# A change to a kernel

A Trainium2 kernel in Tile for eight cores. Each change is traced through the code before it is run; then its result is given, and at the end why.

## The inputs

From the reference program:

~~~python
D_MODEL = 1024
BATCH = 1
SEQ = 512
DEPTH = 2
N_MIXERS = 2
N_A_LAYERS = (DEPTH + 1) // 2
N_B_LAYERS = DEPTH // 2
D_FF = 2816
CHUNK = 128
A_INNER = D_MODEL
A_GROUPS = 8
A_GROUP_DIM = A_INNER // A_GROUPS
B_HEADS = 16
B_HEAD_DIM = D_MODEL // B_HEADS
Q_BLOCK = 128
RMS_EPS = 1e-6
LN_EPS = 1e-5
kernel_name = "hybrid_gmlp_stickbreak_macaron"
_drawn_inputs = setup_float32
def setup_float32(seed: int = 0) -> dict:
    key = jax.random.key(0)
    ks = jax.random.split(key, 16)
    f32 = jnp.float32
    def dense(k, shape, fan_in):
        return jax.random.normal(k, shape, f32) * (fan_in ** -0.5)
    x = jax.random.normal(ks[0], (BATCH, SEQ, D_MODEL), f32)
    norm_pre = 1.0 + 0.05 * jax.random.normal(ks[1], (DEPTH, 3, D_MODEL), f32)
    norm_post = 1.0 + 0.05 * jax.random.normal(ks[2], (DEPTH, 3, D_MODEL), f32)
    ffn_w_gate = dense(ks[3], (DEPTH, 2, D_MODEL, D_FF), D_MODEL)
    ffn_w_up = dense(ks[4], (DEPTH, 2, D_MODEL, D_FF), D_MODEL)
    ffn_w_down = dense(ks[5], (DEPTH, 2, D_FF, D_MODEL), D_FF)
    a_w_in = dense(ks[6], (N_A_LAYERS, D_MODEL, 2 * A_INNER), D_MODEL)
    a_ln_g = 1.0 + 0.05 * jax.random.normal(ks[7], (N_A_LAYERS, A_INNER), f32)
    a_w_s = dense(ks[8], (N_A_LAYERS, A_GROUPS, CHUNK, CHUNK), CHUNK)
    a_b_s = 1.0 + 0.1 * jax.random.normal(ks[9], (N_A_LAYERS, A_GROUPS, CHUNK), f32)
    a_w_out = dense(ks[10], (N_A_LAYERS, A_INNER, D_MODEL), A_INNER)
    b_w_qkv = dense(ks[11], (N_B_LAYERS, D_MODEL, 3 * D_MODEL), D_MODEL)
    b_w_o = dense(ks[12], (N_B_LAYERS, D_MODEL, D_MODEL), D_MODEL)
    return {"x": x, "norm_pre": norm_pre, "norm_post": norm_post,
            "ffn_w_gate": ffn_w_gate, "ffn_w_up": ffn_w_up, "ffn_w_down": ffn_w_down,
            "a_w_in": a_w_in, "a_ln_g": a_ln_g, "a_w_s": a_w_s, "a_b_s": a_b_s,
            "a_w_out": a_w_out, "b_w_qkv": b_w_qkv, "b_w_o": b_w_o}
def setup_float32(seed=0):
    import zlib
    import numpy as np
    out = dict(_drawn_inputs(seed))
    spreads = {}
    factors = {}
    for name, (base, spread) in spreads.items():
        noise = np.random.default_rng([zlib.crc32(name.encode()), seed]).standard_normal(out[name].shape)
        drawn = base * np.exp(spread * noise) if base else spread * noise
        out[name] = __import__('jax').numpy.asarray(drawn.astype(out[name].dtype))
    for name, factor in factors.items():
        out[name] = (out[name] * factor).astype(out[name].dtype)
    return out
def setup_inputs():
    return {k: jnp.asarray(v).astype(jnp.bfloat16) for k, v in setup_float32(0).items()}
~~~

## The kernel

This version passes the check below.

~~~python
import heapq
from contextlib import ExitStack
import ml_dtypes
import numpy as np
from concourse import bass, mybir
ALL = ("core_a", "core_b", "hbm")
BF = mybir.dt.bfloat16
F32 = mybir.dt.float32
I32 = mybir.dt.int32
ACT = mybir.ActivationFunctionType
ALU = mybir.AluOpType
MAGIC = float(0x5F370000)
C0, C1, C2 = 1.8800034, -1.2589496, 0.37894249
G8 = [list(range(8))]
def input_shard_spec():
    return {
        "ffn_w_gate": (None, None, None, ALL),
        "ffn_w_up": (None, None, None, ALL),
        "ffn_w_down": (None, None, ALL, None),
        "a_ln_g": (None, ALL),
        "a_w_s": (None, ALL, None, None),
        "a_b_s": (None, ALL, None),
        "a_w_out": (None, ALL, None),
        "b_w_o": (None, ALL, None),
    }
PE, AC, DV, PL = "pe", "ac", "dv", "pl"
LAT = {PE: 200, AC: 165, DV: 130, PL: 130}
DMA_LEAD, DMA_TAIL = 350, 200
ACT_SWITCH = 1283
def cdve(n):
    return 69 + n / 0.96
def cact(n):
    return 52 + n / 1.2
def cpe(k, n):
    return k * max(27.0, n / 1.94)
class Slot:
    def __init__(self, res):
        self.res, self.idx, self.left = res, None, 0
class Task:
    __slots__ = ("eng", "dur", "fn", "succ", "ndep", "lat", "acq", "rel", "prio", "ready", "fset", "seq", "end", "start", "name", "dma", "pred")
class Sched:
    def __init__(self, units):
        self.tasks, self.units, self.level = [], units, 0.0
    def add(self, eng, dur, fn, deps=(), lat=None, acq=(), rel=(), ready=0.0, fset=None, name="", dma=0):
        t = Task()
        t.dma, t.pred = dma, [d for d in deps if d is not None]
        t.eng, t.dur, t.fn, t.lat, t.fset, t.name = eng, dur, fn, LAT[eng] if lat is None else lat, fset, name
        t.acq, t.rel, t.ready, t.succ, t.ndep, t.prio = list(acq), list(rel), ready, [], 0, self.level
        t.seq = len(self.tasks)
        for d in deps:
            if d is not None:
                d.succ.append(t)
                t.ndep += 1
        for r in t.rel:
            r.left += 1
        self.tasks.append(t)
        return t
    def run(self):
        free = {r: list(range(n)) for r, n in self.units.items()}
        busy = dict.fromkeys((PE, AC, DV, PL), 0.0)
        loaded, dma_free = None, 0.0
        wait = {e: [] for e in busy}
        events = []
        n = 0
        def push(time, kind, payload):
            nonlocal n
            heapq.heappush(events, (time, n, kind, payload))
            n += 1
        for t in self.tasks:
            if t.ndep == 0:
                push(t.ready, 0, t)
        for e in busy:
            push(0.0, 2, e)
        order = []
        while events:
            now = events[0][0]
            while events and events[0][0] <= now:
                _, _, kind, p = heapq.heappop(events)
                if kind == 0:
                    heapq.heappush(wait[p.eng], (-p.prio, p.seq, p))
                elif kind == 1:
                    free[p.res].append(p.idx)
            for e in busy:
                if busy[e] > now:
                    continue
                held, pick = [], None
                while wait[e]:
                    item = heapq.heappop(wait[e])
                    need = {}
                    for sl in item[2].acq:
                        need[sl.res] = need.get(sl.res, 0) + 1
                    if all(len(free[r]) >= k for r, k in need.items()):
                        pick = item[2]
                        break
                    held.append(item)
                for item in held:
                    heapq.heappush(wait[e], item)
                if pick is None:
                    continue
                for sl in pick.acq:
                    sl.idx = free[sl.res].pop(0)
                dur = pick.dur
                if pick.fset and pick.fset != loaded:
                    dur += ACT_SWITCH
                    loaded = pick.fset
                pick.start, pick.end = now, now + dur
                busy[e] = pick.end
                if pick.dma:
                    dma_free = max(pick.end + (DMA_LEAD if e == PL else 1100), dma_free) + pick.dma
                    pick.lat = dma_free + DMA_TAIL - pick.end
                order.append(pick)
                push(pick.end, 2, e)
                for sl in pick.rel:
                    sl.left -= 1
                    if sl.left == 0:
                        push(pick.end + pick.lat, 1, sl)
                for s in pick.succ:
                    s.ndep -= 1
                    s.ready = max(s.ready, pick.end + (0 if s.eng == pick.eng == PE else pick.lat))
                    if s.ndep == 0:
                        push(s.ready, 0, s)
        assert len(order) == len(self.tasks), "schedule is stuck"
        self.order = order
        return max(t.end for t in order)
    def fill(self, make, res, least=500.0, unit=131.0):
        taken = []
        for t in self.order:
            for sl in t.acq:
                if sl.res == res:
                    taken.append([t.start, sl])
        spans = []
        for start, sl in taken:
            end = max(t.end + t.lat for t in self.tasks if sl in t.rel)
            spans.append((start, end))
        out, last = [], 0.0
        for t in self.order:
            if t.eng == PE:
                gap = t.start - last
                if gap > least and not any(a < t.start and b > last for a, b in spans):
                    n = int((gap - 200) / unit)
                    if n > 0:
                        out.append(make(n))
                last = t.end
            out.append(t.fn)
        self.calls = out
    def emit(self):
        for fn in self.calls:
            fn()
class K:
    def __init__(self, tc, ins, outs, es):
        self.tc, self.ins, self.out, self.es = tc, ins, outs[0], es
        self.nc = tc.nc
        P = lambda name, bufs=1: es.enter_context(tc.sbuf_pool(name=name, bufs=bufs))
        self.wp = P("weights")
        self.wk = P("work")
        pp = es.enter_context(tc.psum_pool(name="ps", bufs=1))
        bank = lambda name: pp.tile([128, 512], F32, name=name)
        self.banks = {
            "g": [bank("g0"), bank("g1")],
            "u": [bank("u0")],
            "d": [bank("d0"), bank("d1")],
            "t": [bank("t0")],
            "s": [bank("s0"), bank("s1")],
        }
        self.S = Sched({r: len(b) for r, b in self.banks.items()})
        self.xt = [self.wp.tile([128, 1024], BF, name=f"xt{c}") for c in range(4)]
        self.recv = [self.wp.tile([128, 1024], BF, name=f"recv{c}") for c in range(4)]
        self.sta = [self.wp.tile([128, 48], F32, name=f"sta{c}") for c in range(4)]
        self.turn = [0] * 4
        self.uid = 0
    def ps(self, slot, n, dt=F32, p=128):
        b = self.banks[slot.res][slot.idx][:]
        if dt != F32:
            b = b.bitcast(dt)
        return b[0:p, 0:n]
    def sb(self, shape, dt, name, bufs=4):
        box = []
        def get():
            if not box:
                box.append(self.wk.tile(shape, dt, name=name, bufs=bufs))
            return box[0]
        return get
    def consts(self):
        nc, wp = self.nc, self.wp
        g = nc.gpsimd
        v = nc.vector
        self.zero = wp.tile([128, 256], BF, name="zero")
        v.memset(self.zero[:], 0.0)
        onesf = wp.tile([128, 128], F32, name="onesf")
        v.memset(onesf[:], 1.0)
        identf = wp.tile([128, 128], F32, name="identf")
        g.affine_select(identf[:], onesf[:], pattern=[[-1, 128]], compare_op=ALU.is_equal, fill=0.0, base=0, channel_multiplier=1)
        self.ident = wp.tile([128, 128], BF, name="ident")
        v.tensor_copy(self.ident[:], identf[:])
        self.sel = wp.tile([128, 16], BF, name="sel")
        with nc.allow_low_precision("0/1 values"):
            v.tensor_reduce(self.sel[:], identf[:].rearrange("p (a r) -> p r a", r=16), mybir.AxisListType.X, ALU.add)
        self.avg = wp.tile([128, 128], BF, name="avg")
        v.memset(self.avg[:], 1.0 / 1024.0)
        self.onesf = onesf
        hi = float(np.float32(1e-6).astype(ml_dtypes.bfloat16))
        lo = float(np.float32(1e-6 - hi).astype(ml_dtypes.bfloat16))
        self.eps = wp.tile([2, 128], BF, name="eps")
        v.memset(self.eps[:], lo)
        v.memset(self.eps[0:1, :], hi)
        self.one2 = wp.tile([2, 16], BF, name="one2")
        v.memset(self.one2[:], 1.0)
        self.mhalf = wp.tile([128, 1], F32, name="mhalf")
        v.memset(self.mhalf[:], -0.5)
    def late_consts(self):
        nc, wp = self.nc, self.wp
        g = nc.gpsimd
        onesb = wp.tile([128, 128], BF, name="onesb")
        g.memset(onesb[:], 1.0)
        self.trilT = wp.tile([128, 128], BF, name="trilT")
        g.affine_select(self.trilT[:], onesb[:], pattern=[[1, 128]], compare_op=ALU.is_ge, fill=0.0, base=0, channel_multiplier=-1)
        zz = wp.tile([128, 128], BF, name="zz")
        g.memset(zz[:], 0.0)
        self.caus = wp.tile([128, 128], BF, name="caus")
        g.affine_select(self.caus[:], zz[:], pattern=[[-1, 128]], compare_op=ALU.is_gt, fill=-30000.0, base=0, channel_multiplier=1)
    def w_tiles(self):
        wp, nc = self.wp, self.nc
        self.wg, self.wu, self.wd = [], [], []
        for f in range(4):
            a = wp.tile([128, 8, 384], BF, name=f"wg{f}")
            b = wp.tile([128, 8, 384], BF, name=f"wu{f}")
            for t in (a, b):
                nc.vector.memset(t[:, :, 352:384], 0.0)
            self.wg.append(a)
            self.wu.append(b)
            self.wd.append(wp.tile([128, 3, 1024], BF, name=f"wd{f}"))
    def ffn_pieces(self, f):
        ins = self.ins
        l, j = f // 2, f % 2
        out = []
        def up(t, src, k0, k1):
            return lambda e: e.dma_start(out=t[:, k0:k1, 0:352], in_=src[k0 * 128:k1 * 128, :].rearrange("(k p) f -> p k f", p=128))
        for t, k in ((self.wg[f], "ffn_w_gate"), (self.wu[f], "ffn_w_up")):
            out += [up(t, ins[k][l, j], k0, k0 + 2) for k0 in range(0, 8, 2)]
        d = ins["ffn_w_down"][l, j]
        for i, n in enumerate((128, 128, 96)):
            out.append(lambda e, i=i, n=n: e.dma_start(out=self.wd[f][0:n, i, :], in_=d[i * 128:i * 128 + n, :]))
        return out
    def g_pieces(self, pid):
        ins, wp = self.ins, self.wp
        self.win = wp.tile([128, 8, 256], BF, name="win")
        self.wsr = wp.tile([128, 128], BF, name="wsr")
        self.bsb = wp.tile([128, 128], BF, name="bsb")
        self.lng = wp.tile([128, 1], BF, name="lng")
        self.wout = wp.tile([128, 1024], BF, name="wout")
        w = ins["a_w_in"][0]
        return [
            lambda e: e.dma_start(out=self.win[:, :, 128:256], in_=w[:, bass.ds(pid * 128 + 1024, 128)].rearrange("(k p) f -> p k f", p=128)),
            lambda e: e.dma_start(out=self.win[:, :, 0:128], in_=w[:, bass.ds(pid * 128, 128)].rearrange("(k p) f -> p k f", p=128)),
            lambda e: e.dma_start(out=self.wsr[:], in_=ins["a_w_s"][0, 0]),
            lambda e: e.dma_start(out=self.bsb[:], in_=ins["a_b_s"][0, 0:1, :].broadcast_to([128, 128])),
            lambda e: e.dma_start(out=self.lng[:], in_=ins["a_ln_g"][0].rearrange("(p o) -> p o", o=1)),
            lambda e: e.dma_start(out=self.wout[:], in_=ins["a_w_out"][0]),
        ]
    def a_pieces(self, pid):
        ins, wp = self.ins, self.wp
        self.wqkv = wp.tile([128, 8, 384], BF, name="wqkv")
        self.wo = wp.tile([128, 1024], BF, name="wo")
        w = ins["b_w_qkv"][0]
        out = []
        for i in range(3):
            for k0 in (0, 4):
                out.append(lambda e, i=i, k0=k0: e.dma_start(
                    out=self.wqkv[:, k0:k0 + 4, i * 128:(i + 1) * 128],
                    in_=w[k0 * 128:k0 * 128 + 512, bass.ds(pid * 128 + i * 1024, 128)].rearrange("(k p) f -> p k f", p=128)))
        out.append(lambda e: e.dma_start(out=self.wo[:], in_=ins["b_w_o"][0]))
        return out
    def xchg(self, c, dst, src, deps, name, **pat):
        sem = self.cc.sems[2 * c + self.turn[c] % 2]
        self.turn[c] += 1
        def go():
            inc = self.cc.remote_dma_broadcast_einops(dst, src(), remote_sem=sem, **pat)
            self.cc.wait_inc(sem, inc, acquire=[dst])
        return self.S.add(PL, 150, go, deps, name=name, dma=40 if name[0:2] == 'st' else 730)
    def idle(self, n):
        def go():
            for _ in range(n):
                self.nc.tensor.matmul(self.banks["u"][0][:, 0:256], self.zero[:, 0:128], self.zero[:], start=True, stop=True)
        return go
    def rsqrt(self, x, p, dep):
        r = self.sb([p, 1], F32, f"r{p}", 8)
        g = self.nc.gpsimd
        return r, self.S.add(PL, 505, lambda: g.tensor_tensor(r()[:], x()[:], self.mhalf[0:p, :], ALU.pow), [dep], name="pow")
    def rms(self, src, deps, rel, tag):
        nc, S, v = self.nc, self.S, self.nc.vector
        sq = self.sb([128, 8, 16], BF, "sq", 4)
        a = S.add(AC, cact(128), lambda: nc.scalar.activation(sq()[:], src(), ACT.Square), deps, rel=rel, name="sq")
        sl = Slot("s")
        def mm():
            ss = self.ps(sl, 16)
            for kt in range(8):
                nc.tensor.matmul(ss, self.avg[:], sq()[:, kt, :], start=kt == 0, stop=False)
            nc.tensor.matmul(ss, self.eps[:], self.one2[:], start=False, stop=True)
        k = S.add(PE, 300, mm, [a], acq=[sl], name="ss" + tag)
        x = lambda: self.ps(sl, 16)
        y = self.sb([128, 16], F32, "ny", 8)
        t = self.sb([128, 16], F32, "nt", 8)
        w = self.sb([128, 16], F32, "nw", 8)
        k = S.add(DV, 82, lambda: v.tensor_scalar(y()[:].bitcast(I32), x().bitcast(I32), -0.5, MAGIC, ALU.mult, ALU.add), [k], name="n0")
        k = S.add(DV, 85, lambda: v.tensor_tensor(t()[:], y()[:], y()[:], ALU.mult), [k], name="n1")
        k = S.add(DV, 85, lambda: v.tensor_tensor(t()[:], t()[:], x(), ALU.mult), [k], rel=[sl], name="n2")
        k = S.add(DV, 77, lambda: v.tensor_scalar(w()[:], t()[:], C2, C1, ALU.mult, ALU.add), [k], name="n3")
        k = S.add(DV, 85, lambda: v.tensor_tensor(t()[:], w()[:], t()[:], ALU.mult), [k], name="n4")
        k = S.add(DV, 85, lambda: v.scalar_tensor_tensor(y()[:], t()[:], C0, y()[:], ALU.add, ALU.mult), [k], name="n5")
        return (lambda: y()[:].unsqueeze(1).broadcast_to([128, 8, 16])), k
    def post(self, c, n, final=False):
        nc, v, S = self.nc, self.nc.vector, self.S
        recv = self.recv[c]
        T = Slot("t")
        def red():
            f = self.ps(T, 128)
            for kt in range(8):
                nc.tensor.matmul(f[:, kt * 16:(kt + 1) * 16], recv[:, kt * 128:(kt + 1) * 128], self.sel[:], start=True, stop=True)
        a = S.add(PE, 220, red, [self.R[c]], acq=[T], name=f"fT{c}")
        f = lambda: self.ps(T, 128).rearrange("p (k r) -> p k r", k=8)
        fg = self.sb([128, 8, 16], F32, "fg", 4)
        r, k = self.rms(f, [a], [T], f"post{c}")
        b = S.add(DV, cdve(128), lambda: v.tensor_tensor(fg()[:], f(), self.gT[:, 1, n, :].unsqueeze(2).broadcast_to([128, 8, 16]), ALU.mult), [a], rel=[T])
        b = S.add(DV, cdve(128), lambda: v.tensor_tensor(fg()[:], fg()[:], r(), ALU.mult), [k, b])
        h = self.hT[c]
        if final:
            hb = self.sb([128, 8, 16], BF, "hb", 4)
            k = S.add(DV, cdve(128), lambda: v.tensor_tensor(hb()[:], h[:], fg()[:], ALU.add), [b, self.H[c]])
            return hb, k
        self.H[c] = S.add(DV, cdve(128), lambda: v.tensor_tensor(h[:], h[:], fg()[:], ALU.add), [b, self.H[c]])
    def pre(self, c, n):
        nc, v, S = self.nc, self.nc.vector, self.S
        h = self.hT[c]
        r, k = self.rms(lambda: h[:], [self.H[c]], [], f"pre{c}")
        hg = self.sb([128, 8, 16], F32, "hg", 4)
        b = S.add(PL, 411, lambda: nc.gpsimd.tensor_tensor(hg()[:], h[:], self.gT[:, 0, n, :].unsqueeze(2).broadcast_to([128, 8, 16]), ALU.mult), [self.H[c]])
        xn = self.sb([128, 8, 16], BF, "xn", 4)
        k = S.add(DV, cdve(128), lambda: v.tensor_tensor(xn()[:], hg()[:], r(), ALU.mult), [k, b])
        xt = self.xt[c]
        src = lambda: xn()[:].rearrange("p b c -> p (b c)")
        if n in (1, 4):
            self.X[c] = self.xchg(c, xt[:], src, [k], f"ag{c}", repeat="R p (k r) -> S p (k R r)", sizes={"r": 16})
            self.xk[c] = lambda kt: xt[:, kt * 128:(kt + 1) * 128]
        else:
            self.X[c] = self.xchg(c, xt[:], src, [k], f"ag{c}", repeat="R p f -> S p (R f)")
            x4 = xt[:].rearrange("p (a b c) -> p a b c", a=8, b=8)
            self.xk[c] = lambda kt: x4[:, :, kt, :]
    def N(self, c, n):
        self.post(c, n)
        self.pre(c, n + 1)
    def x_load(self, e, c):
        e.dma_start(out=self.xr[c][:], in_=self.ins["x"][0, c * 128:(c + 1) * 128, :])
    def head_loads(self):
        nc, wp, ins = self.nc, self.wp, self.ins
        self.xr = [wp.tile([128, 1024], BF, name=f"xr{c}") for c in range(4)]
        self.gr = wp.tile([96, 128], BF, name="gr")
        sy = nc.sync
        self.x_load(sy, 0)
        for i, k in enumerate(("norm_pre", "norm_post")):
            sy.dma_start(out=self.gr[i * 48:(i + 1) * 48, :], in_=ins[k].rearrange("l n (k p) -> (l n k) p", p=128))
        self.w_tiles()
        p = self.ffn_pieces(0)
        for i, piece in enumerate(p):
            piece(sy)
            if i in (3, 5, 8):
                self.x_load(sy, {3: 1, 5: 2, 8: 3}[i])
        pid = sy.partition_id()
        self.own = wp.tile([64, 1024], BF, name="own")
        for c in range(4):
            sy.dma_start(out=self.own[c * 16:(c + 1) * 16, :], in_=ins["x"][0, bass.ds(pid * 16 + c * 128, 16), :])
        for piece in self.g_pieces(pid):
            piece(sy)
        self.apid = nc.scalar.partition_id()
    def paced_loads(self):
        nc, S = self.nc, self.S
        todo = self.ffn_pieces(1) + self.ffn_pieces(2) + self.a_pieces(self.apid) + self.ffn_pieces(3)
        for i, piece in enumerate(todo):
            S.add(AC, 60, lambda piece=piece: piece(nc.scalar), ready=12000 + 1500 * i, name="load", dma=600)
    def head_tasks(self):
        nc, wp, v, S = self.nc, self.wp, self.nc.vector, self.S
        self.gT = wp.tile([128, 2, 6, 8], F32, name="gT")
        sl = Slot("s")
        def gtr():
            nc.tensor.transpose(self.ps(sl, 96, BF), self.gr[:], self.ident[0:96, 0:96])
        def gcp():
            nc.vector.tensor_copy(self.gT[:].rearrange("p a b c -> p (a b c)"), self.ps(sl, 96, BF))
        def ghalf():
            for n in (0, 2, 3, 5):
                v.tensor_scalar(self.gT[:, 1, n, :], self.gT[:, 1, n, :], 0.5, None, ALU.mult)
        a = S.add(PE, 100, gtr, acq=[sl], ready=2600)
        self.gdep = S.add(DV, cdve(96), gcp, [a], rel=[sl])
        S.add(DV, 4 * 73, ghalf, [self.gdep])
        self.X, self.xk, self.R, self.H = {}, {}, {}, {}
        for c in range(4):
            self.head_chunk(c)
        self.hT = [wp.tile([128, 8, 16], F32, name=f"hT{c}") for c in range(4)]
        T = Slot("t")
        def rmm():
            ps = self.ps(T, 512).rearrange("p (k r) -> p k r", k=8)
            for kt in range(8):
                nc.tensor.matmul(ps[:, kt, :], self.own[:, kt * 128:(kt + 1) * 128], self.ident[0:64, 0:64], start=True, stop=True)
        a = S.add(PE, 8 * 33, rmm, ready=11000, acq=[T])
        for c in range(4):
            self.H[c] = S.add(DV, cdve(128), lambda c=c: v.tensor_copy(self.hT[c][:], self.ps(T, 512).rearrange("p (k r) -> p k r", k=8)[:, :, c * 16:(c + 1) * 16]), [a], rel=[T])
    def head_chunk(self, c):
        nc, v, S = self.nc, self.nc.vector, self.S
        xr, xt = self.xr[c], self.xt[c]
        junk = self.sb([128, 1024], BF, "junk", 2)
        ss = self.sb([128, 2], F32, "hss")
        ms = self.sb([128, 1], F32, "hms")
        xs = self.sb([128, 1024], BF, "xs")
        ready = (2950, 5700, 7600, 9600)[c]
        a = S.add(AC, cact(512) + 93, lambda: nc.scalar.activation(junk()[:, 0:512], xr[:, 0:512], ACT.Square, accum_out=ss()[:, 0:1]), ready=ready)
        b = S.add(DV, 605, lambda: v.scalar_tensor_tensor(junk()[:, 512:1024], xr[:, 512:1024], 1.0, xr[:, 512:1024], ALU.mult, ALU.mult, accum_out=ss()[:, 1:2]), ready=ready)
        a = S.add(DV, 69, lambda: v.tensor_tensor(ms()[:], ss()[:, 0:1], ss()[:, 1:2], ALU.add), [a, b])
        a = S.add(DV, 69, lambda: v.tensor_scalar(ms()[:], ms()[:], 1.0 / 1024.0, 1e-6, ALU.mult, ALU.add), [a])
        r, a = self.rsqrt(ms, 128, a)
        a = S.add(DV, 396, lambda: v.tensor_scalar(xs()[:], xr[:], r()[:, 0:1], None, ALU.mult), [a])
        deps = []
        for hf in range(2):
            sl = Slot("g")
            def tr(hf=hf, sl=sl):
                ps = self.ps(sl, 512, BF)
                for k in range(4):
                    kt = hf * 4 + k
                    nc.tensor.transpose(ps[:, k * 128:(k + 1) * 128], xs()[:, kt * 128:(kt + 1) * 128], self.ident[:])
            b = S.add(PE, cpe(4, 128), tr, [a], acq=[sl])
            if hf == 0:
                def ev(sl=sl):
                    ps = self.ps(sl, 512, BF).rearrange("p (k r) -> p k r", k=4)
                    o = xt[:, 0:512].rearrange("p (k r) -> p k r", k=4)
                    v.tensor_tensor(o, ps, self.gT[:, 0, 0, 0:4].unsqueeze(2).broadcast_to([128, 4, 128]), ALU.mult)
                deps.append(S.add(DV, cdve(512), ev, [b, self.gdep], rel=[sl]))
            else:
                def ev(sl=sl):
                    for k in range(4):
                        nc.scalar.activation(xt[:, 512 + k * 128:640 + k * 128], self.ps(sl, 512, BF)[:, k * 128:(k + 1) * 128], ACT.Copy, scale=self.gT[:, 0, 0, 4 + k:5 + k])
                deps.append(S.add(AC, 4 * cact(128), ev, [b, self.gdep], rel=[sl]))
        self.X[c] = S.add(PL, 0, lambda: None, deps, lat=0)
        self.xk[c] = lambda kt: xt[:, kt * 128:(kt + 1) * 128]
    def F(self, f, c, tanh=False, ready=(0, 0, 0), after=()):
        nc, S, v = self.nc, self.S, self.nc.vector
        xk = self.xk[c]
        X = self.X[c]
        g, u = Slot("g"), Slot("u")
        def mms(w, slot, j):
            def go():
                p = self.ps(slot, 384)
                for kt in range(8):
                    nc.tensor.matmul(p[:, j * 128:(j + 1) * 128], w[:, kt, j * 128:(j + 1) * 128], xk(kt), start=kt == 0, stop=kt == 7)
            return go
        a = None
        for j in range(3):
            a = S.add(PE, cpe(8, 128), mms(self.wg[f], g, j), [X, a], acq=[g] if j == 0 else [], ready=ready[0], name=f"g{f}{c}")
        sg = self.sb([128, 384], BF, "sg")
        if tanh:
            th = self.sb([128, 384], F32, "th", 1)
            s = S.add(AC, cact(384), lambda: nc.scalar.activation(th()[:], self.ps(g, 384), ACT.Tanh, scale=0.5), [a, *after], name="tanh")
            s = S.add(DV, cdve(384), lambda: v.scalar_tensor_tensor(sg()[:], th()[:], 1.0, self.ps(g, 384), ALU.add, ALU.mult), [s], rel=[g])
        else:
            s = S.add(AC, cact(384), lambda: nc.scalar.activation(sg()[:], self.ps(g, 384), ACT.Silu), [a, *after], rel=[g], fset="silu", name="silu")
        self.silu = s
        for j in range(3):
            a = S.add(PE, cpe(8, 128), mms(self.wu[f], u, j), [a], acq=[u] if j == 0 else [], ready=ready[1], name=f"u{f}{c}")
        hm = self.sb([128, 384], BF, "hm")
        if tanh:
            a = S.add(DV, cdve(384), lambda: v.scalar_tensor_tensor(hm()[:], sg()[:], 0.5, self.ps(u, 384), ALU.mult, ALU.mult), [a, s], rel=[u], name="hm")
        else:
            a = S.add(DV, cdve(384), lambda: v.tensor_tensor(hm()[:], sg()[:], self.ps(u, 384), ALU.mult), [a, s], rel=[u], name="hm")
        def down(hf, d):
            def go():
                for j in range(3):
                    k = 96 if j == 2 else 128
                    nc.tensor.matmul(self.ps(d, 512), hm()[0:k, j * 128:(j + 1) * 128], self.wd[f][0:k, j, hf * 512:(hf + 1) * 512], start=j == 0, stop=j == 2)
            return go
        self.scatter(c, down, cpe(3, 512), a, ready[2])
    def scatter(self, c, mm, cost, dep, ready=0.0):
        nc, S = self.nc, self.S
        pt = self.sb([128, 1024], BF, f"pt{c}", 1)
        es = []
        for hf in range(2):
            d = Slot("d")
            dep = S.add(PE, cost, mm(hf, d), [dep], acq=[d], ready=ready, name=f"d{c}")
            es.append(S.add(AC, cact(512), lambda hf=hf, d=d: nc.scalar.copy(pt()[:, hf * 512:(hf + 1) * 512], self.ps(d, 512)), [dep], rel=[d], name=f"pt{c}"))
        self.R[c] = self.xchg(c, self.recv[c][:], lambda: pt()[:], es, f"rs{c}", rearrange="R (S r) f -> S (R r) f")
    def proj_out(self, c, yT, w, dep):
        nc = self.nc
        self.scatter(c, lambda hf, d: lambda: nc.tensor.matmul(self.ps(d, 512), yT()[:], w[:, hf * 512:(hf + 1) * 512], start=True, stop=True), cpe(1, 512), dep)
    def table(self, func, fset, after):
        nc = self.nc
        junk = self.sb([1, 1], F32, "tj", 2)
        return self.S.add(AC, 60, lambda: nc.scalar.activation(junk()[:], self.onesf[0:1, 0:1], func), after, fset=fset, name="table")
    def g_setup(self):
        nc, wp, S = self.nc, self.wp, self.S
        self.wsT = wp.tile([128, 128], BF, name="wsT")
        self.lngf = wp.tile([128, 1], F32, name="lngf")
        sl = Slot("s")
        a = S.add(PE, 80, lambda: nc.tensor.transpose(self.ps(sl, 128, BF), self.wsr[:], self.ident[:]), acq=[sl], ready=17000)
        a = S.add(DV, cdve(128), lambda: nc.vector.tensor_tensor(self.wsT[:], self.ps(sl, 128, BF), self.trilT[:], ALU.mult), [a], rel=[sl])
        self.gset = S.add(DV, 70, lambda: nc.vector.tensor_copy(self.lngf[:], self.lng[:]), [a])
    def G(self, c, after=()):
        nc, v, S = self.nc, self.nc.vector, self.S
        xk, X = self.xk[c], self.X[c]
        gv, gu = Slot("g"), Slot("u")
        def vmm():
            for kt in range(8):
                nc.tensor.matmul(self.ps(gv, 128), xk(kt), self.win[:, kt, 128:256], start=kt == 0, stop=kt == 7)
        def umm():
            for kt in range(8):
                nc.tensor.matmul(self.ps(gu, 128), self.win[:, kt, 0:128], xk(kt), start=kt == 0, stop=kt == 7)
        vg = self.sb([128, 128], F32, "vg", 4)
        ug = self.sb([128, 128], F32, "ug", 4)
        st = self.sb([128, 6], F32, "st", 4)
        a = S.add(PE, cpe(8, 128), vmm, [X], acq=[gv], name=f"v{c}")
        a = S.add(AC, cact(128), lambda: nc.scalar.activation(vg()[:], self.ps(gv, 128), ACT.Gelu), [a, *after], rel=[gv], fset="gelu", name="gelu")
        a = S.add(DV, cdve(128), lambda: v.bn_stats(st()[:], vg()[:]), [a])
        sta = self.sta[c]
        a = self.xchg(c, sta[:], lambda: st()[:], [a], f"st{c}", repeat="R p f -> S p (R f)")
        b = S.add(PE, cpe(8, 128), umm, [X], acq=[gu], name=f"uu{c}")
        b = S.add(AC, cact(128), lambda: nc.scalar.activation(ug()[:], self.ps(gu, 128), ACT.Gelu), [b, *after], rel=[gu], fset="gelu", name="gelu")
        self.gelu = b
        mv = self.sb([128, 2], F32, "mv", 4)
        ve = self.sb([128, 1], F32, "ve", 4)
        a = S.add(DV, 119, lambda: v.bn_aggr(mv()[:], sta[:].rearrange("p (a b) -> p a b", a=8)), [a])
        a = S.add(DV, 69, lambda: v.tensor_scalar(ve()[:], mv()[:, 1:2], 1e-5, None, ALU.add), [a])
        r, a = self.rsqrt(ve, 128, a)
        vn = self.sb([128, 128], BF, "vn", 4)
        a = S.add(DV, 256, lambda: v.tensor_scalar(vn()[:], vg()[:], mv()[:, 0:1], r()[:, 0:1], ALU.subtract, ALU.mult), [a])
        sl = Slot("s")
        a = S.add(PE, 66, lambda: nc.tensor.matmul(self.ps(sl, 128), vn()[:], self.wsT[:], start=True, stop=True), [a, self.gset], acq=[sl], name=f"S{c}")
        t = self.sb([128, 128], F32, "gt", 4)
        a = S.add(DV, 263, lambda: v.scalar_tensor_tensor(t()[:], self.ps(sl, 128), self.lngf[:, 0:1], self.bsb[:], ALU.mult, ALU.add), [a], rel=[sl])
        y = self.sb([128, 128], BF, "gy", 4)
        a = S.add(DV, cdve(128), lambda: v.tensor_tensor(y()[:], t()[:], ug()[:], ALU.mult), [a, b])
        self.proj_out(c, y, self.wout, a)
    def a_setup(self):
        nc, wp = self.nc, self.wp
        self.kT = wp.tile([128, 512], BF, name="kT")
        self.prod = [[wp.tile([128, 129 + 128 * c], F32, name=f"prod{h}{c}") for c in range(4)] for h in range(2)]
        for h in range(2):
            for c in range(4):
                nc.gpsimd.memset(self.prod[h][c][:, 128 + 128 * c:], 1.0)
        self.vv = [wp.tile([128, 128], BF, name=f"vv{c}") for c in range(4)]
        self.qz = [wp.tile([128, 2, 128], BF, name=f"qz{c}") for c in range(4)]
        for c in range(4):
            nc.gpsimd.memset(self.qz[c][:], 0.0)
        self.kdone = {}
    def A(self, c):
        nc, v, S = self.nc, self.nc.vector, self.S
        xk, X = self.xk[c], self.X[c]
        qk = Slot("g")
        def proj(i):
            def go():
                p = self.ps(qk, 384)[:, i * 128:(i + 1) * 128]
                for kt in range(8):
                    w = self.wqkv[:, kt, i * 128:(i + 1) * 128]
                    a, b = (xk(kt), w) if i == 2 else (w, xk(kt))
                    nc.tensor.matmul(p, a, b, start=kt == 0, stop=kt == 7)
            return go
        pk = S.add(PE, cpe(8, 128), proj(1), [X], acq=[qk], name=f"k{c}")
        pq = S.add(PE, cpe(8, 128), proj(0), [X, pk], name=f"q{c}")
        pv = S.add(PE, cpe(8, 128), proj(2), [X, pq], name=f"v{c}")
        qz, kT, vv = self.qz[c], self.kT, self.vv[c]
        n = (c + 1) * 128
        kd = S.add(AC, cact(128), lambda: nc.scalar.copy(kT[:, n - 128:n], self.ps(qk, 384)[:, 128:256]), [pv], rel=[qk])
        q0 = S.add(AC, cact(128), lambda: nc.scalar.activation(qz[0:64, 0, :], self.ps(qk, 128)[0:64], ACT.Copy, scale=0.125), [pv], rel=[qk])
        q1 = S.add(DV, cdve(128), lambda: v.tensor_scalar(qz[64:128, 1, :], self.ps(qk, 128)[64:128], 0.125, None, ALU.mult), [pv], rel=[qk])
        vd = S.add(AC, cact(128), lambda: nc.scalar.copy(vv[:], self.ps(qk, 384)[:, 256:384]), [pv], rel=[qk])
        self.kdone[c] = (kd, vd)
        aT = self.sb([128, 2, 512], BF, "aT", 2)
        ad = []
        for h in range(2):
            z = Slot("s")
            kp = self.sb([128, 512], F32, "kp", 4)
            aa = self.sb([128, 512], BF, "aa", 4)
            pr = self.prod[h][c]
            tp = Slot("g")
            def zmm(h=h, z=z):
                nc.tensor.matmul(self.ps(z, n), qz[:, h, :], kT[:, 0:n], start=True, stop=False)
                nc.tensor.matmul(self.ps(z, n)[:, n - 128:n], self.ident[:], self.caus[:], start=False, stop=True)
            def trs(h=h, tp=tp, aa=aa):
                for kb in range(c + 1):
                    nc.tensor.transpose(self.ps(tp, n, BF)[:, kb * 128:(kb + 1) * 128], aa()[:, kb * 128:(kb + 1) * 128], self.ident[:])
            a = S.add(PE, cpe(1, n) + 66, zmm, [(q0, q1)[h], *[self.kdone[i][0] for i in range(c + 1)]], acq=[z], name=f"z{c}")
            a = S.add(AC, cact(n), lambda kp=kp, z=z: nc.scalar.activation(kp()[:, 0:n], self.ps(z, n), ACT.Tanh, scale=0.5), [a], rel=[z], name="th")
            a = S.add(AC, cact(n), lambda kp=kp: nc.scalar.activation(kp()[:, 0:n], kp()[:, 0:n], ACT.Copy, scale=-0.5, bias=0.5), [a], name="keep")
            a = S.add(DV, 50 + 2 * n / 0.96, lambda kp=kp, pr=pr: v.tensor_tensor_scan(pr[:, 0:n][:, ::-1], kp()[:, 0:n][:, ::-1], kp()[:, 0:n][:, ::-1], 1.0, ALU.mult, ALU.bypass), [a])
            a = S.add(DV, cdve(n), lambda aa=aa, pr=pr: v.tensor_tensor(aa()[:, 0:n], pr[:, 1:n + 1], pr[:, 0:n], ALU.subtract), [a])
            a = S.add(PE, cpe(c + 1, 128), trs, [a], acq=[tp], name=f"aT{c}")
            ad.append(S.add(AC, cact(n), lambda h=h, tp=tp: nc.scalar.copy(aT()[:, h, 0:n], self.ps(tp, n, BF)), [a], rel=[tp]))
        o = Slot("s")
        oT = self.sb([128, 128], BF, "oT", 4)
        def omm():
            for kb in range(c + 1):
                nc.tensor.matmul(self.ps(o, 256).rearrange("p (h q) -> p h q", h=2), self.vv[kb][:], aT()[:, :, kb * 128:(kb + 1) * 128], start=kb == 0, stop=kb == c)
        a = S.add(PE, cpe(c + 1, 256), omm, ad + [self.kdone[i][1] for i in range(c + 1)], acq=[o], name=f"o{c}")
        e0 = S.add(DV, cdve(128), lambda: v.tensor_copy(oT()[0:64, :], self.ps(o, 256)[0:64, 0:128]), [a], rel=[o])
        e1 = S.add(DV, cdve(128), lambda: v.tensor_copy(oT()[64:128, :], self.ps(o, 256)[64:128, 128:256]), [a, e0], rel=[o])
        self.proj_out(c, oT, self.wo, e1)
    def final(self, c):
        nc, v, S = self.nc, self.nc.vector, self.S
        hb, k = self.post(c, 5, final=True)
        T = Slot("t")
        def trs():
            for kt in range(8):
                nc.tensor.transpose(self.ps(T, 1024, BF, 16)[:, kt * 128:(kt + 1) * 128], hb()[:, kt, :], self.ident[:])
        rows = self.sb([16, 1024], BF, "rows", 2)
        k = S.add(PE, cpe(8, 128), trs, [k], acq=[T])
        a = S.add(DV, cdve(512), lambda: v.tensor_copy(rows()[:, 0:512], self.ps(T, 1024, BF, 16)[:, 0:512]), [k], rel=[T])
        b = S.add(AC, cact(512), lambda: nc.scalar.copy(rows()[:, 512:1024], self.ps(T, 1024, BF, 16)[:, 512:1024]), [k], rel=[T])
        fin = self.xt[c]
        a = self.xchg(c, fin[:], lambda: rows()[:], [a, b], f"fin{c}", repeat="R r f -> S (R r) f")
        S.add(PL, 0, lambda: nc.sync.dma_start(out=self.out[0, c * 128:(c + 1) * 128, :], in_=fin[:]), [a], lat=2000)
def build(k):
    C = range(4)
    S = k.S
    def at(kind, c, fn, *a, **kw):
        S.level = kind - c
        fn(c, *a, **kw)
    NORM, MIX = 2000, 1000
    S.level = 5000
    k.table(ACT.Silu, "silu", [])
    S.level = 3000
    k.head_tasks()
    k.g_setup()
    k.paced_loads()
    gel = []
    at(0, 0, lambda c: None)
    def F(f, c, **kw):
        S.level = -10 * f - c
        k.F(f, c, **kw)
    for c in C:
        F(0, c, tanh=c == 3, ready=(5200, 7600, 10000))
        last_silu = k.silu if c < 3 else last_silu
        at(NORM, c, k.N, 0)
    S.level = 4000
    tg = k.table(ACT.Gelu, "gelu", [last_silu])
    for c in C:
        at(MIX, c, k.G, after=[tg])
        gel.append(k.gelu)
        at(NORM, c, k.N, 1)
    S.level = 4000
    ts = k.table(ACT.Silu, "silu", gel)
    for c in C:
        F(1, c, tanh=c == 0, after=[ts] if c else ())
        at(NORM, c, k.N, 2)
    for c in C:
        F(2, c)
        at(NORM, c, k.N, 3)
    for c in C:
        at(MIX, c, k.A)
        at(NORM, c, k.N, 4)
    for c in C:
        F(3, c)
        at(NORM, c, k.final)
def kernel(tc, ins, outs):
    with ExitStack() as es:
        k = K(tc, ins, outs, es)
        nc = tc.nc
        k.head_loads()
        k.consts()
        k.late_consts()
        k.a_setup()
        shared = [t[:] for t in (*k.xt, *k.recv, *k.sta)]
        with tc.collective(replica_groups=G8, shared_outs=shared, sems=8) as cc:
            k.cc = cc
            build(k)
            k.S.run()
            k.S.fill(k.idle, "u")
            E = mybir.EngineType
            with tc.manual_schedule(engines={E.PE, E.Activation, E.DVE, E.Pool}):
                k.S.emit()
~~~

## The check

Each version is built for the chip and then run in the instruction-level simulator with its race detector on. The run must end, and the outputs must be finite and agree with the reference within bounds. A version can fail by a data race, a semaphore race, a deadlock, NaN or inf, wrong values, a read of memory that it has not written, or a refusal by the build. The simulator fills memory that was never written with NaN and refuses most reads of bytes that still belong to an earlier tile. Tile gives a tile its slot at its first write; tiles of one tag take their slots in the order in which the code first writes them, while other ready work may be reordered; a deadlock over slots is found when the kernel is built.

## Change 1, to the kernel above

~~~diff
--- before.py
+++ after.py
@@ -165,6 +165,7 @@
         self.S = Sched({r: len(b) for r, b in self.banks.items()})
         self.xt = [self.wp.tile([128, 1024], BF, name=f"xt{c}") for c in range(4)]
         self.recv = [self.wp.tile([128, 1024], BF, name=f"recv{c}") for c in range(4)]
+        self.fin = [self.wp.tile([128, 2048], BF, name=f"fin{c}") for c in range(4)]
         self.sta = [self.wp.tile([128, 48], F32, name=f"sta{c}") for c in range(4)]
         self.turn = [0] * 4
         self.uid = 0
@@ -197,13 +198,22 @@
             v.tensor_reduce(self.sel[:], identf[:].rearrange("p (a r) -> p r a", r=16), mybir.AxisListType.X, ALU.add)
         self.avg = wp.tile([128, 128], BF, name="avg")
         v.memset(self.avg[:], 1.0 / 1024.0)
-        self.onesf = onesf
-        hi = float(np.float32(1e-6).astype(ml_dtypes.bfloat16))
-        lo = float(np.float32(1e-6 - hi).astype(ml_dtypes.bfloat16))
+        self.onesf, self.identf = onesf, identf
+        self.sel32 = wp.tile([128, 32], BF, name="sel32")
+        v.memset(self.sel32[:], 0.0)
+        self.mod32 = wp.tile([128, 128], F32, name="mod32")
+        with nc.allow_low_precision("0/1 values"):
+            v.tensor_reduce(self.sel32[:, 0:16], identf[:].rearrange("p (a r) -> p r a", r=16), mybir.AxisListType.X, ALU.add)
+            v.tensor_reduce(self.mod32[:, 0:32], identf[:].rearrange("p (a r) -> p r a", r=32), mybir.AxisListType.X, ALU.add)
+        v.tensor_scalar(self.mod32[:, 0:32], self.mod32[:, 0:32], 1.0 / 1024.0, None, ALU.mult)
+        for i in range(1, 4):
+            v.tensor_copy(self.mod32[:, 32 * i:32 * i + 32], self.mod32[:, 0:32])
+        hi = float(np.float32(0.25e-6).astype(ml_dtypes.bfloat16))
+        lo = float(np.float32(0.25e-6 - hi).astype(ml_dtypes.bfloat16))
         self.eps = wp.tile([2, 128], BF, name="eps")
         v.memset(self.eps[:], lo)
         v.memset(self.eps[0:1, :], hi)
-        self.one2 = wp.tile([2, 16], BF, name="one2")
+        self.one2 = wp.tile([2, 64], BF, name="one2")
         v.memset(self.one2[:], 1.0)
         self.mhalf = wp.tile([128, 1], F32, name="mhalf")
         v.memset(self.mhalf[:], -0.5)
@@ -292,23 +302,26 @@
         a = S.add(AC, cact(128), lambda: nc.scalar.activation(sq()[:], src(), ACT.Square), deps, rel=rel, name="sq")
         sl = Slot("s")
         def mm():
-            ss = self.ps(sl, 16)
-            for kt in range(8):
-                nc.tensor.matmul(ss, self.avg[:], sq()[:, kt, :], start=kt == 0, stop=False)
+            ss = self.ps(sl, 64)
+            q = sq()[:].rearrange("p k r -> p (k r)")
+            nc.tensor.matmul(ss, self.avg[:], q[:, 0:64], start=True, stop=False)
+            nc.tensor.matmul(ss, self.avg[:], q[:, 64:128], start=False, stop=False)
             nc.tensor.matmul(ss, self.eps[:], self.one2[:], start=False, stop=True)
-        k = S.add(PE, 300, mm, [a], acq=[sl], name="ss" + tag)
-        x = lambda: self.ps(sl, 16)
+        k = S.add(PE, 105, mm, [a], acq=[sl], name="ss" + tag)
+        xx = self.sb([128, 16], F32, "nx", 8)
+        x = lambda: xx()[:]
+        k = S.add(DV, 136, lambda: v.tensor_reduce(xx()[:], self.ps(sl, 64).rearrange("p (k r) -> p r k", k=4), mybir.AxisListType.X, ALU.add), [k], rel=[sl], name="nr")
         y = self.sb([128, 16], F32, "ny", 8)
         t = self.sb([128, 16], F32, "nt", 8)
         w = self.sb([128, 16], F32, "nw", 8)
         k = S.add(DV, 82, lambda: v.tensor_scalar(y()[:].bitcast(I32), x().bitcast(I32), -0.5, MAGIC, ALU.mult, ALU.add), [k], name="n0")
         k = S.add(DV, 85, lambda: v.tensor_tensor(t()[:], y()[:], y()[:], ALU.mult), [k], name="n1")
-        k = S.add(DV, 85, lambda: v.tensor_tensor(t()[:], t()[:], x(), ALU.mult), [k], rel=[sl], name="n2")
+        k = S.add(DV, 85, lambda: v.tensor_tensor(t()[:], t()[:], x(), ALU.mult), [k], name="n2")
         k = S.add(DV, 77, lambda: v.tensor_scalar(w()[:], t()[:], C2, C1, ALU.mult, ALU.add), [k], name="n3")
         k = S.add(DV, 85, lambda: v.tensor_tensor(t()[:], w()[:], t()[:], ALU.mult), [k], name="n4")
         k = S.add(DV, 85, lambda: v.scalar_tensor_tensor(y()[:], t()[:], C0, y()[:], ALU.add, ALU.mult), [k], name="n5")
         return (lambda: y()[:].unsqueeze(1).broadcast_to([128, 8, 16])), k
-    def post(self, c, n, final=False):
+    def post(self, c, n):
         nc, v, S = self.nc, self.nc.vector, self.S
         recv = self.recv[c]
         T = Slot("t")
@@ -323,10 +336,6 @@
         b = S.add(DV, cdve(128), lambda: v.tensor_tensor(fg()[:], f(), self.gT[:, 1, n, :].unsqueeze(2).broadcast_to([128, 8, 16]), ALU.mult), [a], rel=[T])
         b = S.add(DV, cdve(128), lambda: v.tensor_tensor(fg()[:], fg()[:], r(), ALU.mult), [k, b])
         h = self.hT[c]
-        if final:
-            hb = self.sb([128, 8, 16], BF, "hb", 4)
-            k = S.add(DV, cdve(128), lambda: v.tensor_tensor(hb()[:], h[:], fg()[:], ALU.add), [b, self.H[c]])
-            return hb, k
         self.H[c] = S.add(DV, cdve(128), lambda: v.tensor_tensor(h[:], h[:], fg()[:], ALU.add), [b, self.H[c]])
     def pre(self, c, n):
         nc, v, S = self.nc, self.nc.vector, self.S
@@ -597,20 +606,52 @@
         e0 = S.add(DV, cdve(128), lambda: v.tensor_copy(oT()[0:64, :], self.ps(o, 256)[0:64, 0:128]), [a], rel=[o])
         e1 = S.add(DV, cdve(128), lambda: v.tensor_copy(oT()[64:128, :], self.ps(o, 256)[64:128, 128:256]), [a, e0], rel=[o])
         self.proj_out(c, oT, self.wo, e1)
+    def final_setup(self):
+        nc, wp, S = self.nc, self.wp, self.S
+        self.h4 = [wp.tile([128, 256], F32, name=f"h4{c}") for c in range(4)]
+        g4 = wp.tile([128, 256], BF, name="g4")
+        self.g4f = wp.tile([128, 256], F32, name="g4f")
+        for cb in range(4):
+            self.nc.sync.dma_start(out=g4[32 * cb:32 * cb + 32, :], in_=self.ins["norm_post"][1, 2:3, cb * 256:(cb + 1) * 256].broadcast_to([32, 256]))
+        S.add(DV, 202, lambda: nc.vector.tensor_scalar(self.g4f[:], g4[:], 0.5, None, ALU.mult), ready=30000)
+    def rows_res(self, c):
+        nc, v, S = self.nc, self.nc.vector, self.S
+        sl = Slot("s")
+        h = self.hT[c]
+        def trs():
+            for kt in range(8):
+                cb = kt // 2
+                nc.tensor.matmul(self.ps(sl, 256)[32 * cb:32 * cb + 16, (kt % 2) * 128:(kt % 2) * 128 + 128], h[:, kt, :], self.identf[:], start=True, stop=True, tile_position=(0, 32 * cb))
+        a = S.add(PE, 8 * 264, trs, [self.H[c]], acq=[sl], name="hr")
+        self.HR[c] = S.add(AC, cact(256), lambda: nc.scalar.copy(self.h4[c][:], self.ps(sl, 256)), [a], rel=[sl])
     def final(self, c):
         nc, v, S = self.nc, self.nc.vector, self.S
-        hb, k = self.post(c, 5, final=True)
+        recv = self.recv[c]
         T = Slot("t")
-        def trs():
-            for kt in range(8):
-                nc.tensor.transpose(self.ps(T, 1024, BF, 16)[:, kt * 128:(kt + 1) * 128], hb()[:, kt, :], self.ident[:])
-        rows = self.sb([16, 1024], BF, "rows", 2)
-        k = S.add(PE, cpe(8, 128), trs, [k], acq=[T])
-        a = S.add(DV, cdve(512), lambda: v.tensor_copy(rows()[:, 0:512], self.ps(T, 1024, BF, 16)[:, 0:512]), [k], rel=[T])
-        b = S.add(AC, cact(512), lambda: nc.scalar.copy(rows()[:, 512:1024], self.ps(T, 1024, BF, 16)[:, 512:1024]), [k], rel=[T])
-        fin = self.xt[c]
-        a = self.xchg(c, fin[:], lambda: rows()[:], [a, b], f"fin{c}", repeat="R r f -> S (R r) f")
-        S.add(PL, 0, lambda: nc.sync.dma_start(out=self.out[0, c * 128:(c + 1) * 128, :], in_=fin[:]), [a], lat=2000)
+        def red():
+            for cb in range(4):
+                nc.tensor.matmul(self.ps(T, 256)[32 * cb:32 * cb + 32, :], self.sel32[:], recv[:, cb * 256:(cb + 1) * 256], start=True, stop=True, tile_position=(0, 32 * cb))
+        a = S.add(PE, 4 * 132, red, [self.R[c]], acq=[T], name=f"fT{c}")
+        junk = self.sb([128, 256], BF, "fj", 2)
+        pp_ = self.sb([128, 1], F32, "fp", 4)
+        k = S.add(AC, cact(256) + 93, lambda: nc.scalar.activation(junk()[:], self.ps(T, 256), ACT.Square, accum_out=pp_()[:]), [a], rel=[T])
+        fg = self.sb([128, 256], F32, "fgr", 2)
+        b = S.add(DV, cdve(256), lambda: v.tensor_tensor(fg()[:], self.ps(T, 256), self.g4f[:], ALU.mult), [a], rel=[T])
+        sl = Slot("s")
+        k = S.add(PE, 110, lambda: nc.tensor.matmul(self.ps(sl, 1), self.mod32[:], pp_()[:], start=True, stop=True), [k], acq=[sl], name="fs")
+        ms = self.sb([128, 1], F32, "fms", 4)
+        k = S.add(DV, 69, lambda: v.tensor_scalar(ms()[:], self.ps(sl, 1), 1e-6, None, ALU.add), [k], rel=[sl])
+        r, k = self.rsqrt(ms, 128, k)
+        o = self.sb([128, 256], BF, "fo", 2)
+        k = S.add(DV, cdve(256), lambda: v.scalar_tensor_tensor(o()[:], fg()[:], r()[:, 0:1], self.h4[c][:], ALU.mult, ALU.add), [k, b, self.HR[c]])
+        fin = self.fin[c]
+        a = self.xchg(c, fin[:], lambda: o()[:], [k], f"fin{c}", repeat="R p f -> S p (R f)")
+        def store():
+            for cb in range(4):
+                (nc.sync, nc.scalar)[cb % 2].dma_start(
+                    out=self.out[0, c * 128:(c + 1) * 128, cb * 256:(cb + 1) * 256].rearrange("(a r) f -> r a f", r=16),
+                    in_=fin[32 * cb:32 * cb + 16, :].rearrange("p (a f) -> p a f", a=8))
+        S.add(AC, 120, store, [a], lat=2000)
 def build(k):
     C = range(4)
     S = k.S
@@ -650,8 +691,12 @@
     for c in C:
         at(MIX, c, k.A)
         at(NORM, c, k.N, 4)
+    k.HR = {}
+    S.level = 3000
+    k.final_setup()
     for c in C:
         F(3, c)
+        at(-100, c, k.rows_res)
         at(NORM, c, k.final)
 def kernel(tc, ins, outs):
     with ExitStack() as es:
@@ -661,7 +706,7 @@
         k.consts()
         k.late_consts()
         k.a_setup()
-        shared = [t[:] for t in (*k.xt, *k.recv, *k.sta)]
+        shared = [t[:] for t in (*k.xt, *k.recv, *k.sta, *k.fin)]
         with tc.collective(replica_groups=G8, shared_outs=shared, sems=8) as cc:
             k.cc = cc
             build(k)
~~~

### Trace

1. The diff, in order.
- `__init__`: four `fin` tiles, `[128, 2048]` BF.
- `consts`: `identf` kept; new `sel32` and `mod32`; `eps` set to 0.25e-6; `one2` widened to 64 columns.
- `rms`: ten matmuls become three into 64 columns of an `s` bank; a DVE reduce writes new tag `nx`; the `s` slot is released at `nr`.
- `post`: the final branch and tag `hb` are removed.
- `final_setup`: `h4`, `g4`, `g4f`, four SP DMAs, one DVE task.
- `rows_res`: eight fp32 matmuls into an `s` bank, one ACT copy to `h4`.
- `final`: row layout; tags `fj`, `fp`, `fgr`, `fms`, `fo`; exchange into `fin`; four stores from SP and ACT. Tag `rows` goes.
- `build`, `kernel`: the calls, and `fin` added to `shared`.

2. `rms`. `q[:, 0:64]` holds kt 0..3 and `q[:, 64:128]` kt 4..7, column kt*16+r. The first matmul has `start=True`, the next two accumulate. `eps` puts 0.25e-6 in each of 64 columns, and `"p (k r) -> p r k", k=4` sums four of them, giving 1e-6. `one2` is `[2, 64]`, matching. `nr` is the sole PSUM reader, and n0 and n2 read `xx`, so the earlier release is right. Closed.

3. Constants. `sel32[p, r]` is 1 for p%16 == r with r < 16, and columns 16..31 are zeroed by the memset first. `mod32[p, m]` is 1/1024 where p%32 == m%32, after the three copies. Both reduces stand inside `allow_low_precision`. Closed.

4. `rows_res`. For kt=0 the output is partitions 0..15, columns 0..127; kt=3 gives cb=1, partitions 32..47, columns 128..255; kt=7 gives 96..111, columns 128..255. lhsT `h[:, kt, :]` is `[128, 16]` F32 and rhs `identf` is F32, so dtypes agree. Each output's start partition equals its column tile, as the Trainium skill's TensorE page requires. The second `start=True` in a quadrant clears written-bits only, not data (its PSUM page), and nothing accumulates.
Does the ACT copy of all 128 partitions read unwritten rows 16..31 of a quadrant? Both `s` banks are one tile each for the whole kernel, so no other tile is involved. Columns 0..255 were filled on all partitions by attention's `zmm` (n = 256 for c=1, up to 512) and `omm` (256 columns), if both banks took one before the first `rows_res`. That is likely, since `rows_res(0)` needs A(0)'s whole exchange and has the lowest level, but it is not proved. The stale rows reach `o` rows 16..31, which the store skips.

5. `final` arithmetic. `red` writes 32 partitions per cb, all 128 together, so T is fully written. `pp_` is the row sum for one column block, and `mod32` adds the four blocks of row r. With 1e-6 added and power -0.5 the scale is right; `g4f` holds 0.5 times `norm_post[1, 2]`, which is `gT` index 5. Junk rows are zero in `red`, so `pp_` is zero there. Closed.

6. Exchange and store. `"R p f -> S p (R f)"` gives 8*256 = 2048 columns, the width of `fin`. Row 32*cb+r, column R*256+f maps to output row c*128+R*16+r, column cb*256+f; both store sides have shape `[16, 8, 256]`. `own` used x rows pid*16+c*128, consistent. The number of exchanges per chunk is unchanged, so `turn` alternates as before; a peer sends `fin` only after receiving this core's last `rs`, which follows its previous use of that semaphore. The stores sit on ACT and SP after the `wait_inc` with `acquire=[dst]`. Closed.

7. Tag `fgr`, two slots. The third `fg` write needs chunk 0's `o` earlier on DVE, and `o` needs `HR[0]`, whose PE task is level -100, below F(3, c) at -30-c. If PE has no gap until F(3, 3) is done, `fg` of chunk 2 would be emitted before `o` of chunk 0, a slot cycle on DVE. `rows_res(0)` is ready a whole ag exchange before F(3, 0), during latency-bound attention, so a gap is probable. Possible, not certain.

8. Space. Is there room for `fin`? Bytes per partition, padded to 32.
Weights pool before: `wg`, `wu`, `wd` 12*6144 = 73728; constants 3424; `win`, `wsr`, `bsb`, `lng`, `wout` 6688; `wqkv`, `wo` 8192; `xr`, `xt`, `recv` 24576; `sta` 768; `gr`, `own`, `gT`, `hT`, `wsT`, `lngf` 5024; `kT`, `prod`, `vv`, `qz` 14592. Sum 136992.
Work pool before: `sq` 1024, `ny`/`nt`/`nw` 1536, `r128` 256, `fg` 2048, `hb` 1024, `hg` 2048, `xn` 1024, `junk` 4096, `hss`/`hms` 256, `xs` 8192, `sg` 3072, `th` 1536, `hm` 3072, `pt` 8192, `tj` 64, `vg`/`ug` 4096, `st`/`mv`/`ve` 384, `vn` 1024, `gt` 2048, `gy` 1024, `kp` 8192, `aa` 4096, `aT` 4096, `oT` 1024, `rows` 4096. Sum 67520.
Before: 204512.

9. Growth: `fin` 16384, `h4` 4096, `g4` 512, `g4f` 1024, `sel32` 64, `mod32` 512, `one2` 96, `nx` 512, `fj` 1024, `fp` 128, `fgr` 2048, `fms` 128, `fo` 1024: 27552. Removed: `hb` 1024 and `rows` 4096. Net 22432, total 226944.
The Trainium skill's SBUF page gives 224 KiB active and about 208 KiB usable after the 16 KiB descriptor scratch: 212992 bytes. The old total fits with 8480 to spare; the new one is over by 13952. Tags have distinct names, so none share slots, and the weights pool lives to the end. With the scratch left out (229376) it would fit, by about 2,300; nothing printed reduces the scratch.

10. Weighing. Indexing, arithmetic and semaphores hold. The space overrun stands on every schedule and is met at build; the `fgr` slot cycle is only possible. The forecast is a refusal by the build for lack of SBUF, with doubt resting on how much scratch is really reserved.

Verdict before the run: the build refuses it (chance of passing: 32 in 100).

### Result

The version was refused by the build.

~~~text
ValueError: Not enough space for pool "work" with 65.6875 kb per partition, max_allocated=0 in MemoryType.SB. There was 51.90625 kb per partition left
Pool allocated at kernel.py:153
~~~

## Trying a fix

Steps 8 to 10 found this. The message's 65.6875 kb for pool "work" is 67264 bytes, which the entries of steps 8 and 9 give; 51.90625 kb left is 53152, so 14112 are missing. `fin`, 16384, set it off. Weight set 0 is dead before set 3 loads, so three shared 6144-byte tiles free 18432.

~~~diff
--- before.py
+++ after.py
@@ -232,5 +232,5 @@
         wp, nc = self.wp, self.nc
         self.wg, self.wu, self.wd = [], [], []
-        for f in range(4):
+        for f in range(3):
             a = wp.tile([128, 8, 384], BF, name=f"wg{f}")
             b = wp.tile([128, 8, 384], BF, name=f"wu{f}")
@@ -240,4 +240,6 @@
             self.wu.append(b)
             self.wd.append(wp.tile([128, 3, 1024], BF, name=f"wd{f}"))
+        for ws in (self.wg, self.wu, self.wd):
+            ws.append(ws[0])
     def ffn_pieces(self, f):
         ins = self.ins
~~~

The pool then has 69.90625 kb for 65.6875. Set 3's first load is the 30th paced piece, ready at 55500 in the schedule, when `F(0, c)` should be long emitted; Tile then makes each load wait for those reads. The zero columns 352 to 383 are never overwritten. The `fgr` slot cycle of step 7 and the unwritten PSUM rows of step 4 may still show, but both look improbable. Chance of passing: 77 in 100.

The patched version passed the check.

The run confirms that both pools now fit, with 4320 bytes to spare, and that the values hold with set 3 in set 0's tiles; it was not run on a chip. The patch cures the fault and keeps the whole change. It gives up one overlap: set 3's loads wait for the reads of set 0 by `F(0, c)`. The `xr` tiles, 8192 bytes last read in `head_chunk`, are another place for reuse.

## Why change 1 failed

All pools that live together must fit one SBUF partition. That rule comes from the message; the SBUF page of the Trainium skill gives about 208 KiB usable. The weights pool lives until the kernel ends, so even a tile used only at the end takes its bytes from the start. Before the change nothing but spare room protected these lines: the four weight sets had tiles of their own and the total still fitted.

On a chip. The build refuses this version, so no program exists and nothing reaches a chip.

The trace in hindsight. The forecast was right. Step 9 decided it: the full byte sum against the usable SBUF. The trace does not print a new total for the work pool alone, but its entries in steps 8 and 9 give 67520 + 4864 - 5120 = 67264, which equals the message's figure exactly.

Step 9's "over by 13952" is false: the message gives 14112. The trace's weights sum, 159680, plus the 53152 left makes 212832, which is 160 below 212992; no printed line shows where the 160 go. The same step's "8480 to spare" rests on the same 212992 and is 160 too high if those bytes were also taken before the change.

Step 1's "ten matmuls become three" is false: eight plus one made nine. Step 4's "has the lowest level" is false: chunk 0 is at -100, and `rows_res` of chunks 1 to 3 at -101 to -103.

The doubts of step 7, the `fgr` cycle, and step 4, unwritten rows, stand in lines that the patched version keeps; it passed, so neither bites there.

To carry over. When a change adds persistent tiles to a kernel whose SBUF is nearly full, sum every pool in bytes per partition, padding and `bufs` included, against about 208 KiB rather than 224; data needed only late can use the tiles of dead weights, provided their last reads come first.
